# A change to a kernel

A Trainium2 kernel in Tile. Each change is traced through the code before it is run; then its result is given, and at the end why.

## The inputs

From the reference program:

~~~python
D_MODEL = 1024
BATCH = 1
SEQ = 1024
DEPTH = 1
GDN_HEADS = 4
GDN_HEAD_DIM = 128
GDN_WIDTH = GDN_HEADS * GDN_HEAD_DIM
ATT_HEADS = 4
ATT_HEAD_DIM = 128
ATT_WIDTH = ATT_HEADS * ATT_HEAD_DIM
CONV_WIDTH = 4
GDN_CHUNK = 64
DILATED_PATTERNS = ((128, 1), (512, 4), (2048, 16))
ATT_BLOCK = 128
ROPE_THETA = 500000.0
ROPE_DIMS = ATT_HEAD_DIM // 4
IN_SPLITS = (3 * GDN_WIDTH,
             4 * GDN_WIDTH,
             4 * GDN_WIDTH + GDN_HEADS,
             4 * GDN_WIDTH + 2 * GDN_HEADS,
             4 * GDN_WIDTH + 2 * GDN_HEADS + ATT_WIDTH,
             4 * GDN_WIDTH + 2 * GDN_HEADS + 2 * ATT_WIDTH)
IN_COLS = 4 * GDN_WIDTH + 2 * GDN_HEADS + 3 * ATT_WIDTH
N_GROUPS = 4
EXPERTS_PER_GROUP = 8
N_EXPERTS = N_GROUPS * EXPERTS_PER_GROUP
TOP_K_IN_GROUP = 2
EXPERT_FF = 512
MOE_BLOCK = 128
DEEPNORM_ALPHA = (2.0 * DEPTH) ** 0.25
DEEPNORM_BETA = (8.0 * DEPTH) ** -0.25
LN_EPS = 1e-5
RMS_EPS = 1e-6
F32 = jnp.float32
~~~

The reference program's inputs, by name, type and shape:

~~~text
x: float32 [1, 1024, 1024]
c: float32 [1, 1024]
positions: int32 [1, 1024]
w_ada: float32 [1, 1024, 6144]
b_ada: float32 [1, 6144]
w_in: float32 [1, 1024, 3592]
conv_w: float32 [1, 4, 1536]
a_log: float32 [1, 4]
dt_bias: float32 [1, 4]
gdn_norm_w: float32 [1, 128]
attn_norm_w: float32 [1, 128]
w_o: float32 [1, 1024, 1024]
ln1_g: float32 [1, 1024]
ln1_b: float32 [1, 1024]
w_router_group: float32 [1, 1024, 4]
b_router_group: float32 [1, 4]
w_router_expert: float32 [1, 1024, 32]
b_router_expert: float32 [1, 32]
w_gate: float32 [1, 32, 1024, 512]
w_up: float32 [1, 32, 1024, 512]
w_down: float32 [1, 32, 512, 1024]
ln2_g: float32 [1, 1024]
ln2_b: float32 [1, 1024]
~~~

## The kernel

This version passes the check below. Parts that the changes do not touch are left out, as marked.

~~~python
import math
import numpy as np
import concourse.bass as bass
import concourse.tile as tile
from concourse import mybir
from concourse.bass_types import dram_disjoint_views
F32 = mybir.dt.float32
F32R = mybir.dt.float32r
BF = mybir.dt.bfloat16
I32 = mybir.dt.int32
U32 = mybir.dt.uint32
AF = mybir.ActivationFunctionType
OP = mybir.AluOpType
AX = mybir.AxisListType
PSUM = bass.MemoryType.PSUM
DRAM = bass.MemoryType.DRAM
P = 128
D = 1024
S = 1024
NT = S // P
KD = D // P
# ... lines 22 to 24 left out
FF = 512
NE = 32
NG = 4
EG = 8
LN_EPS = 1e-5
# ... lines 30 to 34 left out
def const_tables():
# ... lines 36 to 38 left out
    c["ident"] = np.eye(P, dtype=f)
# ... lines 40 to 49 left out
    c["identc"] = np.tile(np.eye(32, dtype=f), (4, 1))
    u = np.arange(1024)
    dist = i[:, None] - (u[None, :] - 896)
    mult = ((dist <= 128).astype(int) + ((dist % 4 == 0) & (dist <= 512)) + (dist % 16 == 0))
# ... lines 54 to 67 left out
    pc[:, 0] = i
    pc[:, 1] = i // 32 + BIG
    pc[0:NE, 3] = CAPS
    pc[0:NE, 4] = BASES
    for k in range(2):
        pc[:, 8 + NT * k:8 + NT * (k + 1)] = 4.0 * (k * S + np.arange(NT)[None, :] * P + i[:, None]) - BIG
    c["pcol"] = pc
    return c
CAP_BLOCKS = [11, 9, 8, 6, 3, 3] + [2] * 11 + [1] * 12 + [3, 2, 2]
TE = 4
E0 = 4
NA = 3
BT_ = 32
BIG = 1048576.0
CAPS = [BT_ * b for b in CAP_BLOCKS]
BASES = [BT_ * sum(CAP_BLOCKS[:r]) for r in range(NE)]
NB = sum(CAP_BLOCKS)
NSLOT = NB * BT_
# ... lines 86 to 94 stand in the diff
    main = np.concatenate([c[n] for n in CONST_ORDER], 1).astype(np.float32)
    return {"k_main": np.ascontiguousarray(main), "k_amask": c["amask"]}
def const_slices():
    c = const_tables()
    o, out = 0, {}
    for n in CONST_ORDER:
        w = c[n].shape[1]
        out[n] = (o, w)
        o += w
    return out, o
def bc(ap, n):
    return ap.to_broadcast(n)
def build(nc, tc, I, out):
    V, A, G, T, SY = nc.vector, nc.scalar, nc.gpsimd, nc.tensor, nc.sync
    def mm(o, l, r, start=True, stop=True):
        return T.matmul(o, l, r, start=start, stop=stop)
    from contextlib import ExitStack
    es = ExitStack()
    with es:
        cp = es.enter_context(tc.tile_pool(name="cp", bufs=1))
        dp = es.enter_context(tc.tile_pool(name="dp", bufs=1, space=DRAM))
        sl, cw = const_slices()
        kc = cp.tile([P, cw], F32, name="kc")
        SY.dma_start(kc, I["k_main"])
        K = {n: kc[:, o:o + w] for n, (o, w) in sl.items()}
        ident = K["ident"]
# ... lines 121 to 125 left out
        mixd = dp.tile([8, P, S], F32, name="mixd")
        modd = dp.tile([4, D], F32, name="modd")
        h2d = dp.tile([S, D], F32, name="h2d")
        x1d = dp.tile([S, D], F32, name="x1d")
        y2d = nc.dram_tensor("y2d", [2 * S, D], F32)[:, :]
        p1 = ExitStack()
        hps = ExitStack()
        hp = hps.enter_context(tc.tile_pool(name="hp", bufs=1, side="right"))
        hhi = hp.tile([P, KD, S], F32R, name="hhi")
        rc = p1.enter_context(tc.tile_pool(name="rc", bufs=1))
        w_in = I["w_in"][0].rearrange("(k p) n -> p k n", p=P)
        wp = hps.enter_context(tc.tile_pool(name="wp", bufs=2, side="right"))
        def load_raw(col):
            raw = wp.tile([P, KD, P], F32, name="wraw", bufs=WR)
            SY.dma_start(raw, w_in[:, :, col:col + P])
            return raw
        def load_ada(n):
            i, k = divmod(n, KD)
            raw = adp.tile([P, D], F32, name="araw", bufs=2)
            SY.dma_start(raw, I["w_ada"][0, k * P:(k + 1) * P, 1024 * (2 + i):1024 * (3 + i)])
            return raw
        sc = cp.tile([P, KD], F32, name="sc")
        a0 = ExitStack()
        ap_ = a0.enter_context(tc.tile_pool(name="ap_", bufs=2))
        pas = ExitStack()
        pa = pas.enter_context(tc.tile_pool(name="pa", bufs=2, space=PSUM))
        c8 = ap_.tile([KD, P], F32, name="c8", bufs=1)
        A.dma_start(c8, I["c"][0].rearrange("(k p) -> k p", p=P))
        xt = []
        def load_x(t):
            x_ = ap_.tile([P, D], F32, name="x_", bufs=NT)
            SY.dma_start(x_, I["x"][0, t * P:(t + 1) * P, :])
            xt.append(x_)
# ... lines 159 to 161 left out
        for k in range(KD):
            w = ap_.tile([P, 2048], F32, name="wad", bufs=KD - 1)
            SY.dma_start(w, I["w_ada"][0, k * P:(k + 1) * P, 0:2048])
            wad.append(w)
# ... lines 166 to 170 left out
        for j in range(4):
            A.dma_start(badb[32 * j:32 * j + 32, :],
                        I["b_ada"][0:1, j * 512:(j + 1) * 512].to_broadcast([32, 512]))
        hst, hlo = {}, {}
        def x_cols(hf, pool, tag):
            for k in range(KD):
                px = pool.tile([P, 4, P], F32, name=tag, bufs=3)
                for t in range(4):
                    T.transpose(px[:, t, :], xt[hf * 4 + t][:, k * P:(k + 1) * P], ident)
# ... lines 180 to 183 left out
        T.transpose(pc8, c8, ident[0:KD, 0:KD])
        csig = ap_.tile([P, KD], F32, name="csig", bufs=1)
        A.activation(csig, pc8, AF.Tanh, scale=0.5)
        V.tensor_scalar(csig, csig, 0.5, 0.5, op0=OP.mult, op1=OP.add)
        V.tensor_tensor(sc, csig, pc8, op=OP.mult)
        def ada_group(ps, ws):
            for k in range(KD):
                for j in range(4):
                    mm(ps[32 * j:32 * j + 32, :], sc[:, k:k + 1].to_broadcast([P, 32]), ws[k][:, j * 512:(j + 1) * 512],
# ... lines 193 to 196 left out
        V.tensor_tensor(rows, pmod, badb, op=OP.add)
        pcol = pa.tile([P, 4, P], F32, name="pcol", bufs=1)
        for j in range(4):
            T.transpose(pcol[:, j, :], rows[:, j * P:(j + 1) * P], ident)
# ... lines 201 to 205 left out
        for hf in range(2):
            if hf == 1:
                pas.close()
                pps = ExitStack()
                pp = pps.enter_context(tc.tile_pool(name="pp", bufs=2, space=PSUM))
                x_cols(1, pp, "pg")
            for k in range(KD):
                sl_ = slice(hf * 512, hf * 512 + 512)
                A.activation(hhi[:, k, sl_], hst[k, hf], AF.Identity, bias=mcol[:, k:k + 1], scale=s1[:, k:k + 1])
# ... lines 215 to 217 left out
                (G if k % 2 else V).tensor_tensor(hlo[k, hf], ht, hhi[:, k, sl_].bitcast(F32), op=OP.subtract)
        a0.close()
        GEN, CH = 3, 3
        def split_w(raw):
# ... lines 222 to 224 left out
            G.tensor_tensor(lo, raw, hi.bitcast(F32), op=OP.subtract)
# ... lines 226 to 229 left out
        def ada_step(n):
            i, k = divmod(n, KD)
            c0 = 1024 * (2 + i)
            raw = adas.pop(n)
            if k == 0:
                state["acc"] = adp.tile([P, D], F32, name="acc", bufs=1)
# ... lines 236 to 238 left out
            if k == KD - 1:
# ... lines 240 to 243 left out
                for j in range(4):
                    A.dma_start(acc[32 * j:32 * j + 32, 0:256],
                                I["b_ada"][0:1, c0 + j * 256:c0 + (j + 1) * 256].to_broadcast([32, 256]))
                V.tensor_tensor(acc[:, 256:512], acc[:, 0:256], pm, op=OP.add)
                A.dma_start(modd[i].rearrange("(r c) -> r c", c=256), acc[0:P:32, 256:512])
        def proj_gen(i):
            name, col, fin = tasks[i]
            hi, lo = ws.pop(i)
            for hf in range(2):
                ps = pp.tile([P, 512], F32, name="pj", bufs=2)
                sl_ = slice(hf * 512, hf * 512 + 512)
                for k in range(KD):
                    if hf == 1 and k == 0:
                        if i + 1 in raws:
                            ws[i + 1] = split_w(raws.pop(i + 1))
                    n = 3 * k
                    for a_, b_ in ((hi, hhi[:, k, sl_]), (hi, hlo[k, hf]), (lo, hhi[:, k, sl_])):
                        mm(ps, a_[:, k, :], b_, start=(n == 0), stop=(n == 3 * KD - 1))
                        n += 1
                    if k == KD - 1:
                        g_ = fin(hf, ps)
                        next(g_)
                        post.append(g_)
# ... lines 267 to 269 left out
        def step_post():
            if post:
                try:
                    next(post[0])
                except StopIteration:
                    post.pop(0)
        def fill(n=1):
            for _ in range(n):
# ... lines 278 to 285 left out
                if state["gen"] is None:
                    if i not in ws:
                        ws[i] = split_w(raws.pop(i))
# ... lines 289 to 295 left out
        def need(name):
            while name not in done:
                assert state["i"] <= state["lim"], name
# ... lines 299 to 309 left out
        gp = gps.enter_context(tc.tile_pool(name="gp", bufs=1))
# ... lines 311 to 332 left out
        V.tensor_tensor(ang, ang, nr, op=OP.add)
# ... lines 334 to 340 left out
        bds = gp.tile([P, 512], F32, name="sq")
        V.memset(bds, 0.0)
        for hf in range(2):
# ... lines 344 to 354 left out
        for hf in range(2):
# ... lines 356 to 360 left out
        V.tensor_scalar(beta, beta, 0.5, 0.5, op0=OP.mult, op1=OP.add)
# ... lines 362 to 395 left out
        V.tensor_tensor(ed, gt, gc, op=OP.subtract)
# ... lines 397 to 411 left out
        def rsqrt(o, x, tag, power=-0.5):
            e = pio2[:, 0:1] if power < 0 else pio2[:, 1:2]
            G.tensor_tensor(o, x, e.to_broadcast(list(x.shape)), op=OP.pow)
# ... lines 415 to 452 left out
        def a_fin(h, i, sc_):
            def fin(hf, ps):
                pool, nb = apool[h]
# ... lines 456 to 476 left out
        def gdn_head(h, prev):
# ... lines 478 to 485 left out
            for hf in range(2):
# ... lines 487 to 495 left out
                sq = gp.tile([P, 4, P], F32, name="sq", bufs=1)
# ... lines 497 to 516 left out
                sq = gp.tile([P, 4, P], F32, name="sq", bufs=1)
# ... lines 518 to 563 left out
            V.tensor_tensor(Uc, K["identc"][:, None, :].to_broadcast([P, NT, 32]), BL, op=OP.subtract)
# ... lines 565 to 625 left out
            W2 = gp.tile([P, 4, P], F32, name="sq", bufs=1).rearrange("p a b -> p (a b)")
# ... lines 627 to 670 left out
            def finish():
# ... lines 672 to 679 left out
                for hf in range(2):
                    p = pch4()
                    for u in range(4):
                        T.transpose(p[:, u, :], o_sb[:, 4 * hf + u, :], ident)
# ... lines 684 to 693 left out
        def attn_head(h, akq, avf, prev, extra):
            for i in range(2):
                x_ = akq[0:32, i, :]
                sh = bp.tile([P, S], F32, name="sc_", bufs=4)[0:32]
                t1 = bp.tile([P, S], F32, name="sc_", bufs=4)[0:32]
                V.stream_shuffle(sh, x_, [(q + 16) % 32 for q in range(32)])
                G.tensor_tensor(t1, x_, cosT, op=OP.mult)
# ... lines 701 to 703 left out
            for hf in range(2):
                p = pg()
                for u in range(4):
                    t = 4 * hf + u
                    T.transpose(p[:, u, :], avf[:, t * P:(t + 1) * P], ident)
# ... lines 709 to 711 left out
            def score(qb):
                w = (qb + 1) * P
                sc_ = bp.tile([P, S], F32, name="sc_", bufs=4)
                pcs = [(0, min(w, 512))] + ([(512, w)] if w > 512 else [])
                for i, (c0, c1) in enumerate(pcs):
                    ps = pg().rearrange("p a b -> p (a b)")
                    mm(ps[:, 0:c1 - c0], akq[:, 1, qb * P:(qb + 1) * P], akq[:, 0, c0:c1])
                    m0 = 896 - qb * P
                    V.tensor_tensor_reduce(sc_[:, c0:c1], ps[:, 0:c1 - c0], amask[:, m0 + c0:m0 + c1], 1.0,
# ... lines 721 to 724 left out
                A.activation(sc_[:, 0:w], sc_[:, 0:w], AF.Exp, bias=sm[:, 1, qb, 0:1],
                             accum_out=sm[:, 2, qb, 0:1])
                return sc_
            def value(qb, sc_):
                PT = bp.tile([P, NT, P], F32, name="PT", bufs=2)
                for b0 in range(0, qb + 1, 4):
                    b1 = min(b0 + 4, qb + 1)
                    p = pg()
                    for b_ in range(b0, b1):
                        T.transpose(p[:, b_ - b0, :], sc_[:, b_ * P:(b_ + 1) * P], ident)
# ... lines 735 to 740 left out
                for b_ in range(qb + 1):
                    mm(po, PT[:, b_, :], vtk[:, b_, :], start=(b_ == 0), stop=(b_ == qb))
                V.tensor_copy(ob[:, qb, :], po)
                oq = bp.tile([P, P], F32, name="oq", bufs=1)
                A.activation(oq, po, AF.Square, accum_out=sm[:, 3, qb, 0:1])
            def finish(hf):
# ... lines 747 to 751 left out
                rsqrt(sm[:, 3, cs, 1], sm[:, 3, cs, 0], "ra")
                V.tensor_tensor(ob[:, cs], ob[:, cs], sm[:, 3, cs, 1:2].to_broadcast([P, 4, P]), op=OP.mult)
                yield
                p = pg()
                for u in range(4):
                    T.transpose(p[:, u, :], ob[:, 4 * hf + u, :], ident)
                pf = p.rearrange("p a b -> p (a b)")
                hs = slice(512 * hf, 512 * hf + 512)
                if h < H - 1:
                    mx = bp.tile([P, 512], F32, name="mxb", bufs=2)
                    A.mul(mx, pf, nw[:, 1:2])
                    A.dma_start(mixd[4 + h][:, hs], mx)
                else:
                    A.mul(mh7[:, hs], pf, nw[:, 1:2])
# ... lines 766 to 770 left out
            for i in range(NT + LA):
# ... lines 772 to 779 left out
                if i >= LA:
                    value(NT - 1 - (i - LA), scs.pop(i - LA))
# ... lines 782 to 787 left out
        gps.close()
        bps = ExitStack()
        bp = bps.enter_context(tc.tile_pool(name="bp", bufs=1, reuse_waits="tile"))
        adp = hps.enter_context(tc.tile_pool(name="adp", bufs=1, side="right"))
        amask = bp.tile([P, S], F32, name="amask")
        SY.dma_start(amask, I["k_amask"])
        wos = ExitStack()
# ... lines 795 to 797 left out
        def load_m(t):
            mraws[t] = mpl.tile([P, KD - 1, P], F32, name="mraw", bufs=1)
            SY.dma_start(mraws[t], mixd[0:KD - 1, :, t * P:(t + 1) * P].rearrange("h p s -> p h s"))
# ... lines 801 to 805 left out
        def wo_gen(t):
            ts = slice(t * P, (t + 1) * P)
            for hf in range(2):
                sl_ = slice(512 * hf, 512 * hf + 512)
                po = wpo[t, hf] = pp.tile([P, 512], F32, name="pj", bufs=2)
                for k in range(KD):
# ... lines 812 to 817 left out
                    for n, (a_, b_) in enumerate(m_):
                        mm(po, a_, b_[:, sl_], start=(k == 0 and n == 0), stop=(k == KD - 1 and n == 2))
                    yield
        def row(tile_, src):
            SY.dma_start(tile_, src.to_broadcast([P, D]))
            return tile_
        lc = {}
        def ln_step(i):
            if i == 1:
                for n_, src in (("G2", modd[2:3, :]), ("l1b", I["ln1_b"]), ("l1g", I["ln1_g"]), ("B2", modd[1:2, :])):
                    lc[n_] = row(lcp.tile([P, D], F32, name=n_), src)
# ... lines 829 to 834 left out
            if i == 9:
                lc["g1r"] = row(wop.tile([P, D], F32, name="wo", bufs=KD + 1), modd[0:1, :])
            if i == LCI[2]:
                A.mul(lc["l1g"], lc["l1g"], ALPHA)
                A.mul(lc["l1b"], lc["l1b"], ALPHA)
        LCI = [7, 8, 9]
        def w_o_step(i):
            ln_step(i)
            if i == 0:
                for k in range(KD):
                    worw[k] = (bp2.tile([P, D], F32, name="wob", bufs=1) if k < 1 else
                               wop.tile([P, D], F32, name="wo", bufs=KD + 1))
                    SY.dma_start(worw[k], I["w_o"][0, k * P:(k + 1) * P, :])
            if i == 4:
                load_m(TORD[0])
            for k in range(WOS[i], WOS[i + 1]) if i < 8 else ():
                {"A": A.copy, "G": G.tensor_copy, "V": V.tensor_copy}[WOH[k]](wohi[:, k, :], worw[k])
                wolo[k] = wop.tile([P, D], F32R, name="wo", bufs=KD + 1)
                (G if WOL[k] == "G" else V).tensor_tensor(wolo[k], worw[k], wohi[:, k, :].bitcast(F32), op=OP.subtract)
# ... lines 854 to 857 left out
        def ada_steps(i):
            for _ in range(ADAN[i]):
# ... lines 860 to 871 left out
        for h in range(H):
# ... lines 873 to 875 left out
            if h == H - 1:
                while state["i"] < len(tasks):
                    fill()
                hps.close()
                wop = wos.enter_context(tc.tile_pool(name="wop", bufs=1, side="right", reuse_waits="tile"))
                wohi = wop.tile([P, KD, D], F32R, name="wohi")
                wolo = {}
                mpl = wos.enter_context(tc.tile_pool(name="mpl", bufs=1, side="right", reuse_waits="tile"))
                bp2 = bps.enter_context(tc.tile_pool(name="bp2", bufs=1, reuse_waits="tile"))
                lcp = wos.enter_context(tc.tile_pool(name="lcp", bufs=1, side="right", reuse_waits="tile"))
                mh7 = mpl.tile([P, S], F32R, name="mh7")
                ml7 = mpl.tile([P, S], F32R, name="ml7")
            prev = attn_head(h, tl_["akq", h], tl_["av", h], prev, w_o_step if h == H - 1 else ada_steps)
        next(prev)
        while state["extra"]:
            fill()
        next(prev)
        bps.close()
        p1.close()
        mp = es.enter_context(tc.tile_pool(name="mp", bufs=1))
# ... lines 896 to 901 stand in the diff
        for q in range(4):
            A.dma_start(g2t[32 * q:32 * q + 32, :],
                        modd[3:4, 256 * q:256 * q + 256].to_broadcast([32, 256]))
        V.tensor_scalar(g2t, g2t, 1.0, None, op0=OP.add)
        lt = mp.tile([P, NT, 36], F32, name="lt")
        onesb = mp.tile([P, P], BF, name="onesb")
        V.memset(onesb, 1.0)
        eide = mp.tile([1, NE], I32, name="eide")
        eidp = mp.tile([1, NE], I32, name="eidp")
        prede = mp.tile([P, 2, NE], F32, name="prede")
        predc = mp.tile([NE, 2], F32, name="predc")
        mes = ExitStack()
        wqa = mes.enter_context(tc.tile_pool(name="wqa", bufs=1, reuse_waits="tile"))
        wpools = {}
        slots, wts, regs = {}, {}, {}
        def load_gu(i, slot, reg):
            wgu = wpools["wgu%d" % slot].tile([P, 2 * KD * FF], F32, name="wgu%d" % slot)
            SY.dma_start(wgu, I["k_wgu"][bass.ds(reg, 1)].rearrange("o p x -> p (o x)"))
            slots[i], wts[i], regs[i] = [slot], [wgu], reg
        def load_d(i, slot):
            wd = wpools["wd%d" % slot].tile([P, 4 * D], F32, name="wd%d" % slot)
            SY.dma_start(wd, I["k_wd"][bass.ds(regs[i], 1)].rearrange("o p x -> p (o x)"))
            slots[i].append(slot)
            wts[i].append(wd)
        def eid_reg(tile_, j):
            return SY.value_load(tile_[0:1, j:j + 1], min_val=0, max_val=NE - 1)
        wpools["wgu0"] = wpools["wd0"] = wqa
        chs = ExitStack()
        chp = chs.enter_context(tc.tile_pool(name="chp", bufs=1))
# ... lines 931 to 937 left out
        V.tensor_copy(striub, K["striu"])
        def choose(t, before, ps):
# ... lines 940 to 948 left out
            pick(lg, NG, K["wdesc"][:, 0:4], mg[:, t:t + 1], ohg)
            V.tensor_scalar(ohg, ohg, -1.0, 1.0e30, op0=OP.add, op1=OP.mult)
            lem = chp.tile([P, NE], F32, name="lem", bufs=2)
            V.tensor_tensor(lem.rearrange("p (g e) -> p g e", g=NG), le.rearrange("p (g e) -> p g e", g=NG),
                            ohg[:, :, None].to_broadcast([P, NG, EG]), op=OP.add)
            wd_ = K["wdesc"][:, 4:36]
# ... lines 955 to 958 left out
            if before is None:
# ... lines 960 to 962 left out
        def places(t, before, ps):
            p_ = ps()[:, 0:NE]
            mm(p_, striub, Mb[:, t], stop=before is None)
            if before is not None:
                mm(p_, onesb, Mc[:, before], start=False)
            V.tensor_copy(pos[:, t], p_)
        def ranks(tl, ps, kr, kc):
            cmp_ = tl([NE, NE])
            V.tensor_scalar(cmp_, kr[0:NE], kc, None, op0=OP.is_equal)
            V.tensor_tensor(cmp_, cmp_, K["striu"][0:NE, 0:NE], op=OP.mult)
            V.scalar_tensor_tensor(cmp_, kr[0:NE], kc, cmp_, op0=OP.is_lt, op1=OP.add)
            prb = ps()
            mm(prb[:, 0:NE], ones[0:NE, :], cmp_)
            prc = ps()
            mm(prc[0:NE, 0:1], cmp_, ones[0:NE, 0:1])
            return prb[:, 0:NE], prc[0:NE, 0:1]
        def by_rank(tl, ps, rcol, dst):
            RH = tl([NE, NE])
            V.tensor_scalar(RH, K["iota"][0:NE, 0:NE], rcol, None, op0=OP.is_equal)
            per = ps()
            mm(per[0:NE, 0:NE], K["pcol"][0:NE, 0:1].to_broadcast([NE, NE]), RH)
            V.tensor_copy(dst, per[0:1, 0:NE])
        def counts(tl, ps, Mt):
            pcb = ps()
# ... lines 987 to 989 left out
            pcc = ps()
# ... lines 991 to 994 left out
        lps = ExitStack()
        lp = lps.enter_context(tc.tile_pool(name="lp", bufs=1, reuse_waits="tile"))
        xrs = {}
        def load_x1(t):
            xrs[t] = lp.tile([P, D], F32, name="xr", bufs=1)
            SY.dma_start(xrs[t], I["x"][0, t * P:(t + 1) * P, :])
        load_x1(TORD[0])
        wr = lp.tile([P, KD, 64], F32, name="wr")
        G.memset(wr, 0.0)
        A.dma_start(wr[:, :, 0:4], I["w_router_group"][0].rearrange("(k p) n -> p k n", p=P))
        A.dma_start(wr[:, :, 4:36], I["w_router_expert"][0].rearrange("(k p) n -> p k n", p=P))
        brt = lp.tile([P, 36], F32, name="brt")
        A.dma_start(brt[:, 0:4], I["b_router_group"].to_broadcast([P, 4]))
        A.dma_start(brt[:, 4:36], I["b_router_expert"].to_broadcast([P, 32]))
        def stage_a(n):
# ... lines 1010 to 1015 left out
            r_ = lp.tile([P, D], F32, name="r_", bufs=1)
            for _ in g_:
# ... lines 1018 to 1031 left out
            mv = lp.tile([P, 8], F32, name="mv", bufs=2)
            V.bn_aggr(mv[:, 0:2], bst)
            V.tensor_scalar(mv[:, 2:3], mv[:, 1:2], LN_EPS, None, op0=OP.add)
            rsqrt(mv[:, 3:4], mv[:, 2:3], "l1")
            V.scalar_tensor_tensor(mv[:, 4:5], mv[:, 0:1], -1.0, mv[:, 3:4], op0=OP.mult, op1=OP.mult)
            xh = lp.tile([P, D], F32, name="xh", bufs=2)
            A.activation(xh, r_, AF.Identity, bias=mv[:, 4:5], scale=mv[:, 3:4])
            h2 = lp.tile([P, D], F32, name="h2", bufs=2)
            V.tensor_tensor(r_, xh, lc["G2"], op=OP.mult)
            V.tensor_tensor(h2, r_, lc["B2"], op=OP.add)
            (SY if n < NT - 1 else A).dma_start(h2d[ts, :], h2)
            G.tensor_tensor(xh, xh, lc["l1g"], op=OP.mult)
            G.tensor_tensor(xh, xh, lc["l1b"], op=OP.add)
            G.dma_start(x1d[ts, :], xh)
            return h2
        def stage_b(n, h2):
            t = TORD[n]
            hT = lp.tile([P, KD, P], F32, name="hT", bufs=2)
            for hf in range(2):
                p = pg()
                for u in range(4):
                    k = 4 * hf + u
                    T.transpose(p[:, u, :], h2[:, k * P:(k + 1) * P], ident)
                A.copy(hT[:, 4 * hf:4 * hf + 4, :], p)
            pl = pch()
            for k in range(KD):
                c_ = 64 * (k % 2)
                mm(pl[c_:c_ + 64, :], wr[:, k, :], hT[:, k, :], start=(k < 2), stop=(k >= KD - 2))
# ... lines 1060 to 1062 left out
            T.transpose(pl2, ltr, ident)
# ... lines 1064 to 1066 left out
        def early(n):
            if n == TE - 1:
                n0 = [0]
                def tle(shape, dt=F32):
                    n0[0] += 1
                    return lp.tile(shape, dt, name="te%d" % n0[0])
# ... lines 1073 to 1077 left out
                for n_ in (lambda i: prede[:, i], lambda i: predc[:, i:i + 1]):
                    V.tensor_scalar(n_(1), n_(0), float(E0), None, op0=OP.is_ge)
                    V.scalar_tensor_tensor(n_(1), n_(0), float(E0 + NA), n_(1), op0=OP.is_lt, op1=OP.mult)
# ... lines 1081 to 1095 left out
        lps.close()
        wos.close()
        pps.close()
        rtk = es.enter_context(tc.tile_pool(name="rtk", bufs=1, side="right"))
        wqb = mes.enter_context(tc.tile_pool(name="wqb", bufs=1, side="right", reuse_waits="tile"))
        wpools["wgu1"] = wpools["wd1"] = wqb
        wqb = mes.enter_context(tc.tile_pool(name="wqb2", bufs=1, side="right", reuse_waits="tile"))
# ... lines 1103 to 1106 left out
        rts = ExitStack()
        rt = rts.enter_context(tc.tile_pool(name="rt", bufs=1, reuse_waits="tile"))
        prs = ExitStack()
        pr = prs.enter_context(tc.tile_pool(name="pr", bufs=1, space=PSUM))
# ... lines 1111 to 1114 left out
        def b3(ap, n):
            return ap[:, :, None].to_broadcast([P, NT, n])
# ... lines 1117 to 1128 left out
        V.tensor_scalar(RHT, prb[0:NE], K["pcol"][0:NE, 0:1], None, op0=OP.is_equal)
# ... lines 1130 to 1132 left out
        mm(pbs[:, 0], K["pcol"][0:NE, 3:4].to_broadcast([NE, P]), RHT)
        mm(pbs[:, 1], K["pcol"][0:NE, 4:5].to_broadcast([NE, P]), RHT)
# ... lines 1135 to 1137 left out
        mm(pcp[0:NE, 0:1], RHT, K["pcol"][0:NE, 3:4])
# ... lines 1139 to 1141 left out
        ovi = tl([NE, 1], I32)
        V.tensor_copy(ovi, ovc[:, 0:1])
        V.tensor_scalar(ovi, ovi, 5, None, op0=OP.arith_shift_right)
        V.tensor_copy(ovc[:, 1:2], ovi)
        pos_ = pr.tile([P, 2, NE], F32, name="pbs", bufs=1)
        mm(pos_[:, 0], ovc[:, 1:2].to_broadcast([NE, P]), K["striu"][0:NE, 0:NE])
        mm(pos_[:, 1], ovc[:, 1:2].to_broadcast([NE, P]), K["triu"][0:NE, 0:NE])
        ovr = rtk.tile([P, 2, NE], F32, name="ovr")
# ... lines 1150 to 1153 left out
        V.tensor_scalar(dlt, ovr[:, 0], 32.0, float(NSLOT), op0=OP.mult, op1=OP.add)
        V.tensor_tensor(dlt, dlt, cbs[:, 0], op=OP.subtract)
        V.tensor_tensor(dlt, dlt, cbs[:, 1], op=OP.subtract)
        bt3 = lambda a_: a_[:, None, :].to_broadcast([P, NT, NE])
        sl3 = tl([P, NT, NE])
        V.tensor_tensor(sl3, pos, bt3(cbs[:, 0]), op=OP.is_ge)
        V.tensor_tensor(sl3, sl3, bt3(dlt), op=OP.mult)
        V.tensor_tensor(sl3, sl3, bt3(cbs[:, 1]), op=OP.add)
        V.tensor_tensor(sl3, sl3, pos, op=OP.add)
        sf = tl([P, 2, NT])
        V.tensor_tensor(oh1, oh1, sl3, op=OP.mult)
        V.tensor_tensor(oh2, oh2, sl3, op=OP.mult)
        V.tensor_reduce(sf[:, 0], oh1, AX.X, OP.add)
        V.tensor_reduce(sf[:, 1], oh2, AX.X, OP.add)
        si_ = tl([P, 2, NT], I32)
        V.tensor_copy(si_, sf)
        bi = tl([P, 2, 2, NT], I32)
        V.tensor_scalar(bi[:, 0], si_, 5, None, op0=OP.arith_shift_right)
        V.tensor_scalar(bi[:, 1], si_, 31, None, op0=OP.bitwise_and)
        bf_ = rtk.tile([P, 2, 2 * NT], F32, name="bf_")
        V.tensor_copy(bf_, bi.rearrange("p a k t -> p a (k t)"))
        se = tl([P, NT, NG])
        V.tensor_tensor(se, lg, b3(mg, NG), op=OP.subtract)
# ... lines 1177 to 1186 left out
        Bh = tl([P, N2, NB])
        V.tensor_tensor(Bh, K["iota"][:, None, 0:NB].to_broadcast([P, N2, NB]),
                        bf_[:, 0, :, None].to_broadcast([P, N2, NB]), op=OP.is_equal)
        Th = rtk.tile([P, 2, N2, 32], F32, name="Th")
        V.tensor_tensor(Th[:, 0], K["iota"][:, None, 0:32].to_broadcast([P, N2, 32]),
                        bf_[:, 1, :, None].to_broadcast([P, N2, 32]), op=OP.is_equal)
        G.tensor_tensor(Th[:, 1], Th[:, 0], gv.rearrange("p k t -> p (k t)")[:, :, None].to_broadcast([P, N2, 32]),
                        op=OP.mult)
        V.tensor_tensor(Th[:, 0], Th[:, 0], K["pcol"][:, 8:24, None].to_broadcast([P, N2, 32]), op=OP.mult)
        ptb = pr.tile([P, 2, 32], F32, name="ptb")
        for a_ in range(N2):
            mm(ptb[0:NB], Bh[:, a_, :], Th[:, :, a_, :], start=(a_ == 0), stop=(a_ == N2 - 1))
        tbs = tl([P, 2, 4, 32])
        for i in range(2):
            V.tensor_copy(tbs[0:NB, i], ptb[0:NB, i, None, :].to_broadcast([NB, 4, 32]))
        pidx = pr.tile([P, 2, NB], F32, name="pidx")
        for i in range(2):
            T.transpose(pidx[:, i, :], tbs[0:NB, i].rearrange("p a b -> p (a b)"), ident[0:NB, 0:NB])
# ... lines 1205 to 1210 stand in the diff
        y2v = [v.rearrange("s (q c) -> (s q) c", c=256) for v in dram_disjoint_views(y2d, NB + 1)]
        def gather_x(pool, idx):
            xg = pool.tile([P, 256], F32, name="xg", bufs=XB)
            G.indirect_dma_start(out=xg, out_offset=None, in_=h2v,
                                 in_offset=bass.IndirectOffsetOnAxis(ap=idx, axis=0),
                                 bounds_check=4 * S - 1, oob_is_err=False)
            return xg
        def scatter_y(b_, idx, yo):
            G.indirect_dma_start(out=y2v[b_], out_offset=bass.IndirectOffsetOnAxis(ap=idx, axis=0), in_=yo,
                                 in_offset=None, bounds_check=8 * S - 1, oob_is_err=False)
        chain = [None]
        def pe(ins):
            if chain[0] is not None:
                tc.add_manual_dep(ins.ins, chain[0].ins.name,
                                  mybir.DependencyInfo(mybir.DependencyClass.NoSync, mybir.DependencyReason.DATA),
                                  reason="order")
            chain[0] = ins
        def block_x(pool, psp, xg):
            px = psp.tile([P, 2, P], F32, name="px", bufs=2)
            for hh in range(2):
                pe(T.transpose(px[:, hh, :], xg[:, hh * P:(hh + 1) * P], ident))
            xT = pool.tile([P, 2, P], F32, name="xT", bufs=3)
            A.copy(xT, px)
            return xT
        def block_gu(pool, psp, xT, wgu):
            wgu = wgu.rearrange("p (k c x) -> p k c x", k=KD, c=4)
            ph = psp.tile([P, 2, P], F32, name="ph", bufs=2)
            for k in range(KD):
                q, hh = divmod(k, 2)
                for c_ in range(4):
                    pe(mm(ph[32 * c_:32 * c_ + 32], xT[:, hh, 32 * q:32 * q + 32], wgu[:, k, c_],
                          start=(k == 0), stop=(k == KD - 1)))
            th = pool.tile([P, P], F32, name="th", bufs=2)
            A.activation(th, ph[:, 0], AF.Silu)
            V.tensor_tensor(th, th, ph[:, 1], op=OP.mult)
            return th
        def block_h(pool, psp, th):
            pt = psp.tile([P, P], F32, name="pt", bufs=2)
            pe(T.transpose(pt, th, ident))
            hT = pool.tile([P, P], F32, name="hT", bufs=2)
            V.tensor_copy(hT, pt)
            return hT
        def block_d(pool, psp, hT, gcol, wd, b_, idx):
            wd = wd.rearrange("p (c d) -> p c d", c=4)
            po = psp.tile([P, 256], F32, name="po", bufs=2)
            for c_ in range(4):
                for n_ in range(4):
                    pe(mm(po[32 * n_:32 * n_ + 32], hT[:, 32 * c_:32 * c_ + 32], wd[:, c_, n_ * 256:(n_ + 1) * 256],
# ... lines 1259 to 1267 stand in the diff
        wpools["wgu3"] = wqc
        xes = ExitStack()
        xp_ = xes.enter_context(tc.tile_pool(name="xp_", bufs=2))
        pm_ = xes.enter_context(tc.tile_pool(name="pm_", bufs=1, space=PSUM))
        b0s = [b_ // BT_ for b_ in BASES]
        ngu = nd = NA
        fgu, fd = list(range(NA, 4)), list(range(NA, 3))
        left = [CAP_BLOCKS[r] for r in ORDER]
        blocks = []
        for i in SEQ:
            blocks.append((i, b0s[ORDER[i]] + CAP_BLOCKS[ORDER[i]] - left[i]))
            left[i] -= 1
        last = {i: n for n, (i, b_) in enumerate(blocks)}
        xgs, xTs, hTs = {}, {}, {}
        nb = len(blocks)
        def ring(slot):
# ... lines 1284 to 1290 stand in the diff
                xgs[n] = gather_x(xp_, idxt[:, b_:b_ + 1])
# ... lines 1292 to 1302 stand in the diff
            chain[0] = None
            with tc.For_i(0, nov, 1):
                bh = xp_.tile([P, N2], F32, name="bh", bufs=1)
                V.tensor_scalar(bh, bf_[:, 0], ctr, None, op0=OP.is_equal)
                pc_ = pm_.tile([P, 2], F32, name="px", bufs=2)
                for i in range(2):
                    for q in range(4):
                        for a_ in range(N2):
                            mm(pc_[32 * q:32 * q + 32, i:i + 1], Th[:, i, a_, :], bh[:, a_:a_ + 1],
                               start=(a_ == 0), stop=(a_ == N2 - 1))
                ic = xp_.tile([P, 4], I32, name="ic", bufs=1)
                gcl = xp_.tile([P, 4], F32, name="gcl", bufs=1)
                V.tensor_scalar(ic[:, 0:1], pc_[:, 0:1], K["pcol"][:, 1:2], None, op0=OP.add)
                V.tensor_scalar(ic[:, 1:2], ic[:, 0:1], ~(4 * S), None, op0=OP.bitwise_and)
                V.tensor_copy(gcl[:, 0:1], pc_[:, 1:2])
                V.tensor_scalar(gcl[:, 1:2], ctr, float(-NB), None, op0=OP.add)
                el = xp_.tile([P, NE], F32, name="el", bufs=1)
# ... lines 1320 to 1331 stand in the diff
        V.memset(ctr, float(NB))
        for n in range(XB):
            G.memset(xp_.tile([P, 256], F32, name="xg", bufs=XB), 0.0)
        for n in range(XB - 1):
            gx(n)
# ... lines 1337 to 1344 stand in the diff
                if fd and nd < ngu and not (gu_ok and ngu <= nd):
                    load_d(nd, fd.pop(0))
                    nd += 1
                elif gu_ok:
                    load_gu(ngu, fgu.pop(0), eid_reg(eidi, ORDER[ngu]))
                    ngu += 1
                else:
                    break
# ... lines 1353 to 1420 stand in the diff
        "b_router_expert", "ln2_g", "ln2_b"]
def expert_arrays(w_gate, w_up, w_down):
    g, u = (np.asarray(w)[0].reshape(NE, KD, P, 4, P) for w in (w_gate, w_up))
    gu = np.stack([g, u], 4).transpose(0, 2, 1, 3, 4, 5).reshape(NE, P, 2 * KD * FF)
    d = np.asarray(w_down)[0].reshape(NE, 4, P, D).transpose(0, 2, 1, 3).reshape(NE, P, 4 * D)
    return {"k_wgu": np.ascontiguousarray(gu), "k_wd": np.ascontiguousarray(d)}
def kernel(**inputs):
    import concourse.bacc as bacc
    from concourse.bass_utils import run_bass_kernel_spmd
    nc = bacc.Bacc("TRN2", target_bir_lowering=False, num_devices=1)
    arrays, aps = {}, {}
    data = {n: np.ascontiguousarray(inputs[n]) for n in _INS}
    data.update(const_arrays())
    data.update(expert_arrays(inputs["w_gate"], inputs["w_up"], inputs["w_down"]))
    for n, a in data.items():
        arrays["in_" + n] = a
        aps[n] = nc.dram_tensor("in_" + n, a.shape, mybir.dt.from_np(a.dtype), kind="ExternalInput").ap()
    out = nc.dram_tensor("out_0", (1, S, D), F32, kind="ExternalOutput").ap()
# ... lines 1439 to 1442 left out
~~~

## The check

Each version is built for the chip and then run in the instruction-level simulator with its race detector on. The run must end, and the outputs must be finite and agree with the reference within bounds. A version can fail by a data race, a semaphore race, a deadlock, NaN or inf, wrong values, a read of memory that it has not written, or a refusal by the build. The simulator fills memory that was never written with NaN and refuses most reads of bytes that still belong to an earlier tile. Tile gives a tile its slot at its first write; tiles of one tag take their slots in the order in which the code first writes them, while other ready work may be reordered; a deadlock over slots is found when the kernel is built. The race detector takes semaphore waits and drains, with what follows from them, as order. Queue order serves between TensorE's matmuls and transposes, except in the row-tile case below; on another engine it does not order a compute instruction's write after an earlier compute instruction's read, whatever the distance. It also counts as data races, when nothing orders them, two engines on one PSUM bank and 32-partition quadrant, reads included; two matmuls from different row tiles of one tiling mode into one bank and quadrant; and two Pool instructions in which different Q7 cores both read or both write the same 16 partitions, the cores being counted from each operand's start partition. A wait on an engine's compute instruction covers its earlier compute instructions. Most reads of SBUF or PSUM bytes last written under another tensor's name are refused, padding included.

## Change 1, to the kernel above

~~~diff
--- before.py
+++ after.py
@@ -86,9 +86,10 @@
 NOVF = 2 * S // BT_ + NE
 ORDER = [29, 30, 31, 11, 3, 8, 7, 9, 25, 19, 22, 4, 2, 27, 14, 1, 5, 13, 18, 10, 21, 15, 0, 6, 16, 28, 17,
          12, 20, 26, 23, 24]
-SEQ = [1, 1, 2, 2, 3, 3, 0, 0, 0, 5, 5, 4, 6, 6, 4, 7, 7, 4, 8, 4, 9, 4, 4, 10, 11, 11, 11, 12, 12, 12, 13,
-       12, 12, 14, 14, 12, 12, 12, 15, 16, 16, 16, 17, 17, 15, 18, 15, 19, 19, 15, 20, 15, 15, 21, 21, 15,
-       15, 15, 22, 23, 23, 22, 24, 24, 22, 25, 22, 26, 22, 22, 27, 27, 22, 28, 22, 29, 22, 22, 22, 30, 31]
+SEQ = [1, 1, 2, 2, 3, 3, 0, 0, 0, 5, 5, 4, 6, 6, 4, 7, 7, 4, 8, 4, 9, 4, 4, 10, 11, 11, 11, 12, 12, 12, 13, 12,
+       12, 14, 14, 12, 12, 12, 15, 16, 16, 16, 17, 17, 15, 18, 15, 19, 19, 15, 20, 15, 15, 21, 21, 15, 15, 15, 22,
+       23, 23, 22, 24, 24, 25, 22, 26, 27, 27, 22, 28, 29, 22, 22, 30, 31, 22, 22, 22, 22, 22]
+LATE = 5
 CONST_ORDER = ["ident", "triu", "striu", "gmask", "lmask", "identc", "freq", "wdesc", "iota", "pcol"]
 def const_arrays():
     c = const_tables()
@@ -896,6 +897,7 @@
         idxt = mp.tile([P, NB], I32, name="idxt")
         gat = mp.tile([P, NB], F32, name="gat")
         sct = mp.tile([P, NB], I32, name="sct")
+        sco = mp.tile([P, NB], I32, name="sco")
         eidi = mp.tile([1, NE], I32, name="eidi")
         novi = mp.tile([1, 1], I32, name="novi")
         g2t = mp.tile([P, 256], F32, name="g2t")
@@ -1205,6 +1207,9 @@
         V.tensor_scalar(sct, pidx[:, 0], K["pcol"][:, 1:2], None, op0=OP.add)
         V.tensor_scalar(idxt, sct, ~(4 * S), None, op0=OP.bitwise_and)
         V.tensor_copy(gat, pidx[:, 1])
+        V.tensor_scalar(sco, sct, 4 * S, None, op0=OP.bitwise_and)
+        V.scalar_tensor_tensor(sco, sco, -2.0, sct, op0=OP.mult, op1=OP.add)
+        V.tensor_scalar(sco, sco, float(4 * S), None, op0=OP.add)
         by_rank(tl, prt, rcol, eidp)
         prs.close()
         h2v = h2d.rearrange("s (q c) -> (s q) c", c=256)
@@ -1259,9 +1264,11 @@
                           start=(c_ == 0), stop=(c_ == 3)))
             yo = pool.tile([P, 256], F32, name="yo", bufs=YB)
             V.scalar_tensor_tensor(yo, po, gcol, g2t, op0=OP.mult, op1=OP.mult)
-            scatter_y(b_, idx, yo)
+            if b_ is not None:
+                scatter_y(b_, idx, yo)
+            return yo
         nov = nc.values_load(novi[0:1, 0:1], min_val=0, max_val=NOVF)
-        XB, YB = 6, 7
+        XB, YB = 6, 6
         rts.close()
         chs.close()
         wqc = mes.enter_context(tc.tile_pool(name="wqc", bufs=1, side="right", reuse_waits="tile"))
@@ -1284,7 +1291,6 @@
             return wpools["wgu%d" % slot].tile([P, 2 * KD * FF], F32, name="wgu%d" % slot)
         def ring_d(slot):
             return wpools["wd%d" % slot].tile([P, 4 * D], F32, name="wd%d" % slot)
-        xall = lnb = None
         def gx(n):
             if n < nb:
                 b_ = blocks[n][1]
@@ -1292,11 +1298,14 @@
         def bx(n):
             if n < nb:
                 xTs[n] = block_x(xp_, pm_, xgs.pop(n))
+        n0 = nb - LATE
+        assert len({i for i, b_ in blocks[n0:]}) == 1
         def down(n):
             i, b_ = blocks[n]
-            block_d(xp_, pm_, hTs.pop(n), gat[:, b_:b_ + 1], wts[i][1], b_, sct[:, b_:b_ + 1])
+            yo = block_d(xp_, pm_, hTs.pop(n), gat[:, b_:b_ + 1], wts[i][1], b_ if n < n0 else None, sct[:, b_:b_ + 1])
             if last[i] == n:
                 fd.append(slots[i][1])
+            return yo
         wgv = I["k_wgu"].rearrange("e p x -> (e p) x")
         wdv = I["k_wd"].rearrange("e p x -> (e p) x")
         def overflow():
@@ -1320,12 +1329,15 @@
                 V.tensor_scalar(el, oend, gcl[:, 1:2], None, op0=OP.is_le)
                 V.tensor_reduce(gcl[:, 2:3], el, AX.X, OP.add)
                 V.scalar_tensor_tensor(ic[:, 2:3], gcl[:, 2:3], 128.0, K["pcol"][:, 0:1], op0=OP.mult, op1=OP.add)
-                wgu, wd = ring(fgu[0]), ring_d(fd[0])
-                for w_, v_ in ((wgu, wgv), (wd, wdv)):
+                wgu = ring(fgu[0])
+                def fetch(w_, v_):
                     G.indirect_dma_start(out=w_, out_offset=None, in_=v_,
                                          in_offset=bass.IndirectOffsetOnAxis(ap=ic[:, 2:3], axis=0))
+                fetch(wgu, wgv)
                 xT = block_x(xp_, pm_, gather_x(xp_, ic[:, 1:2]))
-                block_d(xp_, pm_, block_h(xp_, pm_, block_gu(xp_, pm_, xT, wgu)), gcl[:, 0:1], wd, NB, ic[:, 0:1])
+                hT = block_h(xp_, pm_, block_gu(xp_, pm_, xT, wgu))
+                fetch(wgu[:, 0:4 * D], wdv)
+                block_d(xp_, pm_, hT, gcl[:, 0:1], wgu[:, 0:4 * D], NB, ic[:, 0:1])
                 chain[0] = None
                 V.tensor_scalar(ctr, ctr, 1.0, None, op0=OP.add)
         ctr = rtk.tile([P, 1], F32, name="ctr")
@@ -1337,8 +1349,66 @@
         z0 = xp_.tile([1, NE], I32, name="z0", bufs=1)
         V.tensor_scalar(z0, xgs[1][0:1, 0:NE].bitcast(I32), 0, None, op0=OP.bitwise_and)
         V.tensor_tensor(eidi, eidp, z0, op=OP.bitwise_or)
+        overflow()
         for n in range(2):
             bx(n)
+        late_b = [b_ for i, b_ in blocks[n0:]]
+        x1v = x1d.rearrange("s (q c) -> (s q) c", c=256)
+        y2a = y2d.rearrange("s (q c) -> (s q) c", c=256)
+        ov = [v.rearrange("s (q c) -> (s q) c", c=256) for v in dram_disjoint_views(out[0], LATE)]
+        fsum = rtk.tile([P, 4, BT_], F32, name="fsum")
+        V.tensor_copy(fsum, K["identc"][:, None, :].to_broadcast([P, 4, BT_]))
+        fsum = fsum.rearrange("p a b -> p (a b)")
+        fm = rtk.tile([P, LATE, 8], F32, name="fm")
+        def late_sum(n, yo):
+            j = n - n0
+            V.tensor_tensor_reduce(fx[:, 2 + j], yo, fx[:, 2 + j], 1.0, 0.0, OP.add, OP.add, fm[:, j, 0:1])
+        def late_mean(j):
+            p = pm_.tile([P, P], F32, name="pt", bufs=2)
+            pe(mm(p[:, 0:1], fsum, fm[:, j, 0:1]))
+            V.tensor_scalar(fm[:, j, 1:2], p[:, 0:1], -1.0 / D, None, op0=OP.mult)
+            A.activation(fy[:, LATE + j], fx[:, 2 + j], AF.Square, bias=fm[:, j, 1:2], accum_out=fm[:, j, 2:3])
+        def late_norm(j):
+            p = pm_.tile([P, P], F32, name="pt", bufs=2)
+            pe(mm(p[:, 0:1], fsum, fm[:, j, 2:3]))
+            V.tensor_scalar(fm[:, j, 3:4], p[:, 0:1], 1.0 / D, LN_EPS, op0=OP.mult, op1=OP.add)
+            rsqrt(fm[:, j, 4:5], fm[:, j, 3:4], "l2")
+            z = fx[:, 2 + j]
+            V.scalar_tensor_tensor(z, z, fm[:, j, 1:2], fx[:, 0], op0=OP.add, op1=OP.mult)
+            V.scalar_tensor_tensor(z, z, fm[:, j, 4:5], fx[:, 1], op0=OP.mult, op1=OP.add)
+        PSCALE = (1, 4, 6)
+        PADD = (0, 2, 3, 5, 7)
+        MT = (0, 0, 1, 2, 2)
+        y2r = y2d.rearrange("(k t p) d -> t p k d", k=2, p=P)
+        mvs, yall = {}, []
+        todo = list(range(NT + 1))
+        def combine(t):
+            xa = xall[:, t]
+            ya, yb = (yall[t // 4][:, t % 4, k] for k in range(2))
+            (G if t in PADD else V).tensor_tensor(ya, ya, yb, op=OP.add)
+            mv = mvs[t] = rtk.tile([P, 8], F32, name="mv", bufs=4)
+            V.tensor_tensor_reduce(xa, ya, xa, 1.0, 0.0, OP.add, OP.add, mv[:, 0:1])
+            V.tensor_scalar(mv[:, 1:2], mv[:, 0:1], -1.0 / D, None, op0=OP.mult)
+            A.activation(yb, xa, AF.Square, bias=mv[:, 1:2], accum_out=mv[:, 2:3])
+        def norm(t):
+            xa, mv = xall[:, t], mvs.pop(t)
+            V.tensor_scalar(mv[:, 3:4], mv[:, 2:3], 1.0 / D, LN_EPS, op0=OP.mult, op1=OP.add)
+            rsqrt(mv[:, 4:5], mv[:, 3:4], "l2")
+            V.scalar_tensor_tensor(xa, xa, mv[:, 1:2], lnb[:, 0], op0=OP.add, op1=OP.mult)
+            if t in PSCALE:
+                A.mul(xa, xa, mv[:, 4:5])
+                G.tensor_tensor(xa, xa, lnb[:, 1], op=OP.add)
+            else:
+                V.scalar_tensor_tensor(xa, xa, mv[:, 4:5], lnb[:, 1], op0=OP.mult, op1=OP.add)
+            SY.dma_start(out[0, t * P:(t + 1) * P, :], xa)
+        def main(k):
+            for _ in range(min(k, len(todo))):
+                t = todo.pop(0)
+                if t < NT:
+                    combine(t)
+                if t:
+                    norm(t - 1)
+        xall = lnb = fx = None
         for n, (i, b_) in enumerate(blocks):
             while True:
                 gu_ok = fgu and ngu < NE and ngu <= nd + 1
@@ -1353,68 +1423,57 @@
             if nd == NE and fgu and xall is None:
                 xall = ring(fgu.pop(0)).rearrange("p (t d) -> p t d", d=D)
                 SY.dma_start(xall, x1d.rearrange("(t p) d -> p t d", p=P))
-            if nd == NE and fd and lnb is None:
-                lnb = ring_d(fd.pop(0)).rearrange("p (t d) -> p t d", d=D)
+            if nd == NE and fd and fx is None:
+                w_ = ring_d(fd.pop(0))
+                lnb = w_[:, 0:2 * D].rearrange("p (t d) -> p t d", d=D)
+                fx = w_[:, 2 * D:4 * D].rearrange("p (j c) -> p j c", c=256)
+                V.memset(fx[:, 2:2 + LATE], 0.0)
                 for j, n_ in enumerate(("ln2_g", "ln2_b")):
                     SY.dma_start(lnb[:, j], I[n_].to_broadcast([P, D]))
-            if n == nb - 1:
-                down(n - 1)
-                overflow()
+                    for q in range(4):
+                        A.dma_start(fx[32 * q:32 * q + 32, j], I[n_][:, 256 * q:256 * q + 256].to_broadcast([32, 256]))
+                for j, lb in enumerate(late_b):
+                    G.indirect_dma_start(out=fx[:, 2 + j], out_offset=None, in_=x1v,
+                                         in_offset=bass.IndirectOffsetOnAxis(ap=idxt[:, lb:lb + 1], axis=0),
+                                         bounds_check=4 * S - 1, oob_is_err=False)
             gx(n + XB - 1)
             th = block_gu(xp_, pm_, xTs.pop(n), wts[i][0])
             if last[i] == n:
                 fgu.append(slots[i][0])
-            if 0 < n < nb - 1:
-                down(n - 1)
+            if n:
+                yo = down(n - 1)
+                if n - 1 >= n0:
+                    late_sum(n - 1, yo)
+            if n == n0:
+                for h in range(2):
+                    yall.append(ring(fgu.pop(0)).rearrange("p (t k d) -> p t k d", t=4, k=2))
+                for t in range(NT):
+                    SY.dma_start(yall[t // 4][:, t % 4], y2r[t])
+                fy = ring_d(fd.pop(0)).rearrange("p (j c) -> p j c", c=256)
+                V.memset(fy[:, 0:LATE], 0.0)
+                for j, lb in enumerate(late_b):
+                    G.indirect_dma_start(out=fy[:, j], out_offset=None, in_=y2a,
+                                         in_offset=bass.IndirectOffsetOnAxis(ap=sco[:, lb:lb + 1], axis=0),
+                                         bounds_check=8 * S - 1, oob_is_err=False)
+                for j in range(LATE):
+                    G.tensor_tensor(fx[:, 2 + j], fx[:, 2 + j], fy[:, j], op=OP.add)
             hTs[n] = block_h(xp_, pm_, th)
             bx(n + 2)
-        down(nb - 1)
+            if n - 1 >= n0:
+                late_mean(n - 1 - n0)
+            if n - 2 >= n0:
+                late_norm(n - 2 - n0)
+            if n >= n0:
+                main(MT[n - n0])
+        late_sum(nb - 1, down(nb - 1))
+        late_mean(LATE - 1)
+        late_norm(LATE - 2)
+        late_norm(LATE - 1)
+        main(NT + 1)
+        for j, lb in enumerate(late_b):
+            G.indirect_dma_start(out=ov[j], out_offset=bass.IndirectOffsetOnAxis(ap=idxt[:, lb:lb + 1], axis=0),
+                                 in_=fx[:, 2 + j], in_offset=None, bounds_check=4 * S - 1, oob_is_err=False)
         xes.close()
-        fps = ExitStack()
-        fp = fps.enter_context(tc.tile_pool(name="fp", bufs=1, reuse_waits="tile"))
-        pf_ = fps.enter_context(tc.tile_pool(name="pf_", bufs=1, space=PSUM))
-        yall = [ring(fgu[j]).rearrange("p (t k d) -> p t k d", t=4, k=2) for j in range(2)]
-        PSCALE = (1, 3, 5, 6)
-        PADD = (2, 5)
-        y2r = y2d.rearrange("(k t p) d -> t p k d", k=2, p=P)
-        for t in range(NT):
-            SY.dma_start(yall[t // 4][:, t % 4], y2r[t])
-        def combine(t):
-            ya, yb = (yall[t // 4][:, t % 4, k] for k in range(2))
-            if t in PADD:
-                G.tensor_tensor(ya, ya, yb, op=OP.add)
-                ps = ya
-            else:
-                ps = pf_.tile([P, D], F32, name="ps", bufs=4)
-                for hf in range(2):
-                    for k, y_ in enumerate((ya, yb)):
-                        mm(ps[:, 512 * hf:512 * hf + 512], ident, y_[:, 512 * hf:512 * hf + 512], start=(k == 0),
-                           stop=(k == 1))
-            xa = xall[:, t]
-            mv = fp.tile([P, 8], F32, name="mv", bufs=4)
-            V.tensor_tensor_reduce(xa, ps, xa, 1.0, 0.0, OP.add, OP.add, mv[:, 0:1])
-            V.tensor_scalar(mv[:, 1:2], mv[:, 0:1], -1.0 / D, None, op0=OP.mult)
-            sq = fp.tile([P, D], F32, name="sq", bufs=2)
-            A.activation(sq, xa, AF.Square, bias=mv[:, 1:2], accum_out=mv[:, 2:3])
-            return mv
-        def norm(t, mv):
-            xa = xall[:, t]
-            V.tensor_scalar(mv[:, 3:4], mv[:, 2:3], 1.0 / D, LN_EPS, op0=OP.mult, op1=OP.add)
-            rsqrt(mv[:, 4:5], mv[:, 3:4], "l2")
-            V.scalar_tensor_tensor(xa, xa, mv[:, 1:2], lnb[:, 0], op0=OP.add, op1=OP.mult)
-            if t in PSCALE:
-                A.mul(xa, xa, mv[:, 4:5])
-                G.tensor_tensor(xa, xa, lnb[:, 1], op=OP.add)
-            else:
-                V.scalar_tensor_tensor(xa, xa, mv[:, 4:5], lnb[:, 1], op0=OP.mult, op1=OP.add)
-            SY.dma_start(out[0, t * P:(t + 1) * P, :], xa)
-        mvs = {}
-        for t in range(NT + 1):
-            if t < NT:
-                mvs[t] = combine(t)
-            if t:
-                norm(t - 1, mvs.pop(t - 1))
-        fps.close()
         mes.close()
 _INS = ["x", "c", "positions", "w_ada", "b_ada", "w_in", "conv_w", "a_log", "dt_bias", "gdn_norm_w",
         "attn_norm_w", "w_o", "ln1_g", "ln1_b", "w_router_group", "b_router_group", "w_router_expert",
~~~

### Trace

1. The diff, in order.
   - SEQ is reordered and LATE = 5 is added.
   - `sco` [P, NB] int32 is added in `mp` and computed beside `sct`.
   - `block_d` skips the scatter when `b_` is None and returns `yo`. YB goes from 7 to 6.
   - `down` passes None from n0 = nb - LATE.
   - `overflow` uses one gu slot for both fetches and is called before the block loop.
   - New in `rtk`: `fsum`, `fm` and `mv`. New views: `x1v`, `y2a` and `ov`. New functions: `late_sum`, `late_mean`, `late_norm` and `main`.
   - `fx` shares a wd slot with `lnb`, `fy` takes another, and `yall` takes two gu slots at n == n0.
   - Pools `fp` and `pf_` go. The final scatters go to `ov`.

2. SEQ counts. ORDER[22] = 0, so CAP_BLOCKS gives 11. In the new list 22 occurs once at the end of row two, then after 23,23, after 25 and after 27, twice after 29, and five times at the end: 1+1+1+1+2+5 = 11. Indices 24 and 27 keep two each (ranks 16 and 12), and 25, 26, 28, 29, 30 and 31 keep one each. NB = 11+9+8+6+3+3+22+12+7 = 81, so n0 = 76, and blocks 76..80 are all index 22, as the assert asks. They are blocks 6..10 of rank 0, that is its slots 192..351.

3. `sco`. A live entry holds sct = 4(kS+t)+q. With b = sct & 4096, -2b + sct + 4096 flips the k bit: k = 0 gives +4096, k = 1 gives -4096. All values stay below 2^24, so fp32 arithmetic is exact. A pad holds about 2^20, b = 0, and stays above 8S - 1, so it is skipped. The index is right.

4. Overflow moved. Does its xg slot clash? gx(0..4) takes five of six buffers and the loop's gather takes the sixth. Next comes gx(5) in iteration 0, after bx(0) has read the first. In the loop, `fetch(wgu[:, 0:4 * D], wdv)` is written after `block_gu` has read wgu. It is the same tile, so the write after read is tracked. 4D = 4096 of 8192 columns fit. fgu[0] = 3 was opened in `wqc` and its later load is a new tile under the same tag. y2v[NB] is written before any block's scatter, on rows of its own.

5. Slots near the end. gu slots number four and wd slots three. Once 29 is finished, gu holds 22, 30, 31 and one free slot for `xall`. At the head of n = 76, down(74) of block 30 has run in iteration 75, so fd has one for `fx` if it was not taken earlier. In iteration 76, down(75) frees 31's wd before `fy = ring_d(fd.pop(0))`. The gu slots of 30 and 31 are in fgu by then, so two pops succeed. Expert 22 keeps its own pair. No pop meets an empty list and no slot waits on a later reader.

6. Shapes. `fx` is 2048 floats = 8 rows of 256, with indices 0..6 used. `fy` is 4096 floats = 16 rows, with 0..4 gathered and 5..9 written by the Square. Both gathered ranges have a memset first, so pads are zero. `fx[:, 0:2]` is filled by four DMAs of 32 partitions each for g and b, matching partition 32q+s. `fsum[p, a*32+b]` is 1 where p % 32 = b, so the matmul sums four quarters and gives the sum to each.

7. PSUM and space. Tags px, ph, pt and po have two each, 8 banks. late_mean and late_norm reuse pt, so there is no ninth. `fsum` is 512 B, `fm` 160 B, `sco` 324 B and the mv buffers are small, while YB gives back 1 KiB. With `pf_` gone, no bank is asked for twice.

8. Late arithmetic. fx = x1 row + other expert's y (fy) + yo. Is the other expert's row written before the gather? The gather from `y2a` is issued at n == 76 after down(75), and the token's other entry is on another expert, never among blocks 76..80. late_sum(76) comes in iteration 77, late_mean(0) after it, and late_norm(0) in iteration 78. Iteration 80 does late_norm(2), and the tail does 3 and 4. Columns of `fm` are each written before they are read.

9. Output order. `norm` writes out[0, rows] from SP, and the tail then scatters to `ov[j]`. The five views are declared disjoint among themselves, and their tokens are distinct. The order against the SP writes relies on overlap being tracked between a view and its base, as the y2v writes and y2r reads rely on it in the other direction. The helper's body is not printed. The Trainium skill's "DMA: Bandwidth & Descriptors" says only a completion semaphore gives such an order. This stays a small open risk.

10. What does `y2r` now read? `SY.dma_start(yall[t // 4][:, t % 4], y2r[t])` for t = 0..7 loads all 2S rows of y2d. Earlier, each of the 2S (k, token) rows had exactly one scatter, from a block or from overflow. Now `if b_ is not None: scatter_y(...)` skips blocks 76..80, and nothing else printed writes those rows. y2d comes from `nc.dram_tensor` and no printed line clears it.

11. Are those rows real? Rank 0 is given 352 slots, and the late blocks hold positions 192 upward. The token counts are not printed. Capacities of 11, 9, 8, 6, 3, 3, 2 look fitted to sorted counts, so rank 0 should well exceed 192 tokens. Each token in a late block then leaves one y2d row of 1024 floats unwritten, which the simulator holds as NaN.

12. Where does it go? `combine(t)` adds ya and yb, giving NaN in that token's partition. `tensor_tensor_reduce` puts NaN in xa and mv[:, 0:1], Square puts it in mv[:, 2:3], and `norm` sends the NaN row to out. No matmul mixes partitions here, so it stays in its row, and the `ov` scatter later overwrites just these rows with the right values. The final output would thus be finite. NaN has passed through DMA, Vector, Activation and Pool instructions on the way, though.

13. Do `memset` lines cover it? They clear `fx[:, 2:7]` and `fy[:, 0:5]` only, not y2d or yall. The late path itself reads only the other row (sco), which is written.

14. Weighing. Slots, shapes, PSUM and late arithmetic close. The fault in sight is the full read of y2d, whose late rows no instruction has written. It is met on every schedule in the first such combine, at iteration 78 or after (MT = 0, 0, 1, ...). It should appear as NaN on the way. A pass would need the simulator to tolerate NaN in rows that the last scatter replaces. The order between `norm` and `ov` ranks behind it.

Verdict before the run: it produces NaN or inf (chance of passing: 32 in 100).

### Result

The version produced NaN or inf.

~~~text
NonfiniteError: y2d has 41984 nan elements, 16.015625%
~~~

## Trying a fix

Step 10 found it. 262144 elements, of which 41984 are 16.015625%, is one `y2r[t]` load of 128 × 2 × 1024; the NaNs equal 41 skipped rows. The load itself is refused, so the late rows need finite bytes first; `g2t`, scattered through their unused `y2v` views, supplies them.

~~~diff
--- before.py
+++ after.py
@@ -1354,4 +1354,6 @@
             bx(n)
         late_b = [b_ for i, b_ in blocks[n0:]]
+        for lb in late_b:
+            scatter_y(lb, sct[:, lb:lb + 1], g2t)
         x1v = x1d.rearrange("s (q c) -> (s q) c", c=256)
         y2a = y2d.rearrange("s (q c) -> (s q) c", c=256)
~~~

The five scatters reach every live row of the late blocks, before the `y2r` loads in program order; pads stay out of bounds. `g2t` is finite and has the [P, 256] shape of `yo`. The combined rows are then finite but wrong until the `ov` scatters replace them. No slot or space is added. What remains is the order of `norm`'s writes before the `ov` scatters, and faults in the late path that the stop hid. Chance of passing: 77 in 100.

The patched version passed the check.

The run confirms that finite bytes in the late rows before the `y2r` loads suffice for the check; the patched version was not run on a chip. The unwritten read is gone, since every late row now has a write before the loads, but `g2t` is only a placeholder: the final values of these rows of `out` still come from the `ov` scatters. By the code the patch therefore does not change the final `out`; it meets the check's rule on unwritten memory. The price is five more scatters on the Pool queue, for which the loads must also wait. No part of the change is given up.

## Why change 1 failed

The rule comes from the check: a plain DMA load of float32 DRAM that nothing has written is refused for its NaN, even where its result is later replaced. Before the change each (k, token) row of `y2d` had one scatter, from a block or from `overflow`, written ahead of the loads.

By the code, a chip would read stale bytes there, confined to the same partitions and then overwritten in `out`, provided those stores are ordered (not run on a chip).

The trace in hindsight. The forecast was right, and by the true cause. Step 10 decided it: full read, skipped scatter, no clear. Step 11 left the token counts open; the message settles that unwritten rows were real.

Step 14 is false in "met on every schedule in the first such combine, at iteration 78 or after". The message names `y2d`, whose only reader among those rows is the `y2r[t]` load written at n == n0 = 76, before any `combine`; NaN never had to reach the Vector engine. The same applies to step 12's "NaN has passed through DMA, Vector, Activation and Pool instructions".

Step 9's doubt concerned the order of `norm`'s stores against the `ov` scatters. The patched version leaves those lines as they were and passes, so the simulator accepts them.

To carry over. When a change stops some blocks from writing a DRAM scratch tensor because their results go elsewhere, check every remaining whole-tensor read of it: rows replaced later in the output are still read first, and must have been written.
